# A change to a kernel

A Trainium2 kernel in raw Bass. Each change is traced through the code before it is run; then its result is given, and at the end why.

## The inputs

From the reference program:

~~~python
D_MODEL = 1024
BATCH = 1
SEQ = 256
DEPTH = 2
GRID_W = 64
CTX_LEN = 256
N_EVEN = (DEPTH + 1) // 2
N_ODD = DEPTH // 2
RMS_EPS = 1e-6
POOL_WIDTH = D_MODEL // 2
POOL_WINDOWS = (2, 4, 8, 16)
POOL_GROUP = POOL_WIDTH // len(POOL_WINDOWS)
HG_WIDTH = D_MODEL // 2
HG_HEAD_DIM = 128
HG_HEADS = HG_WIDTH // HG_HEAD_DIM
HG_CHUNK = 64
AB_IN = POOL_WIDTH + 5 * HG_WIDTH
AB_MIX = POOL_WIDTH + HG_WIDTH
ATT_HEAD_DIM = 128
ATT_HEADS = D_MODEL // ATT_HEAD_DIM
ATT_KV_HEADS = 2
ATT_GROUP = ATT_HEADS // ATT_KV_HEADS
ATT_IN = (ATT_HEADS + 2 * ATT_KV_HEADS) * ATT_HEAD_DIM
Q_BLOCK = 128
ROPE_THETA = 10000.0
FFN_HIDDEN = ((8 * D_MODEL + 3 * 256 - 1) // (3 * 256)) * 256
F32 = jnp.float32
CHUNK = 64
D_PLE = 256
N_EVEN_2 = (DEPTH + 1) // 2
N_ODD_2 = DEPTH // 2
D_FF = 2816
A_HEADS = 8
A_KV_HEADS = 2
A_GROUP = A_HEADS // A_KV_HEADS
A_HEAD_DIM = 64
A_WIDTH = A_HEADS * A_HEAD_DIM
A_KV_WIDTH = A_KV_HEADS * A_HEAD_DIM
A_WINDOW = 128
B_WIDTH = 512
B_BLOCKS = 8
def setup_inputs(seed=0):
    out = dict(first_inputs(seed))
    for name, value in second_inputs(seed + 1).items():
        if name != "x":
            out[name + "_2"] = value
    return out
def setup_inputs(seed=0):
    import zlib
    import numpy as np
    out = dict(_drawn_inputs(seed))
    spreads = {}
    factors = {'norm_g': 3.676,
     'hg_lower': 8.0,
     'hg_onorm_g': 8.0,
     'att_qnorm_g': 8.0,
     'att_knorm_g': 8.0,
     'ple_bg_2': 8.0,
     'a_sinks_2': 8.0,
     'b_conv_b_2': 4.898,
     'b_ba_2': 64.0,
     'b_bx_2': 45.448,
     'c_norm_g_2': 25.493}
    for name, (base, spread) in spreads.items():
        noise = np.random.default_rng([zlib.crc32(name.encode()), seed]).standard_normal(out[name].shape)
        drawn = base * np.exp(spread * noise) if base else spread * noise
        out[name] = jnp.asarray(drawn.astype(out[name].dtype))
    for name, factor in factors.items():
        out[name] = (out[name] * factor).astype(out[name].dtype)
    return out
~~~

## The kernel

This version passes the check below. Parts that the changes do not touch are left out, as marked.

~~~python
from contextlib import ExitStack
import numpy as np
import concourse.bass as bass
from concourse import mybir
F32 = mybir.dt.float32
F32R = mybir.dt.float32r
U8 = mybir.dt.uint8
ALU = mybir.AluOpType
ACT = mybir.ActivationFunctionType
AX = mybir.AxisListType
P = 128
D = 1024
DT = D // P
T = 256
T2 = 2 * T
# ... lines 16 to 58 left out
    def mark(self, name, key=None, by=1):
        self.raised[name] = self.raised.get(name, 0) + by
        self.marks[name, key] = self.raised[name]
        return by
    def at(self, name, key=None):
        return 1 if self.counts is None else self.counts[name, key]
class Order:
    def __init__(self, sem):
        self.sem, self.n = sem, 0
    def step(self):
        self.n += 1
        return 1
def bc(ap, shape):
    return ap.broadcast_to(shape)
def build(nc, stream, small, xt, consts, masks, extra, out, counts=None, stop=None, dbg=None):
    with ExitStack() as stack:
        sb = lambda name, shape, dt=F32: stack.enter_context(nc.sbuf_tensor(name, shape, dt))
        S = Signals(nc, stack, counts)
# ... lines 77 to 86 left out
        H = sb("H", [P, DT, T2])
        SQ_R = same_place("SQ_r", [P, DT, T2])
        SQ = sb("SQ", [P, DT, T2])
        RI = sb("RI", [P, T2])
        SM = sb("SM", [P, SMALL_COLS])
        CO = sb("CO", [P, 4 * P])
# ... lines 93 to 99 left out
        PS = stack.enter_context(nc.psum_tensor("PS", [P, 8, 512], F32))
        IDENT, ONES, ROPE, CAUSAL = (CO[:, i * P:(i + 1) * P] for i in range(4))
# ... lines 102 to 119 left out
        def arena(at, *shape, of=AR):
            n = int(np.prod(shape))
            assert at + n <= ARENA_COLS
            v = of[:, at:at + n]
            if len(shape) == 1:
                return v
            names = "abcd"[:len(shape)]
            return v.rearrange(f"p ({' '.join(names)}) -> p {' '.join(names)}",
                               **{c: s for c, s in zip(names, shape)})
# ... lines 129 to 163 left out
        def pe_norm(pe, tag, cols, bank=None):
# ... lines 165 to 178 left out
        def pe_ada_rows(pe, g):
# ... lines 180 to 183 left out
            for c in range(2):
                n = ada_chunk(g) + c
                need_chunk(pe, n)
                for k in range(DT):
                    strip = slice(32 * (k % 4), 32 * (k % 4) + 32)
# ... lines 189 to 191 left out
        def pe_ada_turn(pe, b):
# ... lines 193 to 195 left out
            turned = PS[:, bank, at:at + 8 * n].rearrange("p (g j s) -> p g j s", j=4, s=2)
            for j in range(4):
                ins = pe.matmul(turned[:, :, j, :], MODROW[:, b % 2, j * P:(j + 1) * P], SEL[:, 0:2 * n].rearrange("p (g s) -> p g s", s=2),
# ... lines 199 to 205 left out
        def pe_chunk_split(pe, tag, i, bank):
            pe.wait_ge(split_lo, SPLIT_BASE[tag] + i + 1)
            for j in range(2):
                o = PS[:, bank, j * T:(j + 1) * T]
                for k in range(DT):
                    w = slice(k * 256 + j * P, k * 256 + (j + 1) * P)
# ... lines 212 to 216 left out
        def pe_chunks_as_features_come(pe, tag, chunks, banks):
            for i in chunks:
                pe.wait_ge(split_lo, SPLIT_BASE[tag] + i + 1)
            for k in range(DT):
                if k % 2 == 0:
                    pe.wait_ge(S["x_lo"], S.at("x_lo", (tag, k // 2)))
                for i, bank in zip(chunks, banks):
                    for j in range(2):
                        o = PS[:, bank, j * T:(j + 1) * T]
                        w = slice(k * 256 + j * P, k * 256 + (j + 1) * P)
# ... lines 227 to 232 left out
        def pe_chunk_split_wide(pe, i, bank, stay):
            pe.wait_ge(split_lo, SPLIT_BASE["mix0_in"] + i + 1)
            w_hi, w_lo = W0_HI[i % 3], RING_R[:, (START["mix0_in"] + i) % SLOTS, :]
            for j in range(NCH if stay else 2):
                o = PS[:, bank + j // 2, (j % 2) * 256:(j % 2 + 1) * 256] if stay else PS[:, bank + j, :]
                for k in range(DT):
                    w = slice(k * 256, (k + 1) * 256) if stay else slice(k * 256 + j * P, k * 256 + (j + 1) * P)
                    ts = slice(j * P, (j + 1) * P) if stay else BOTH
# ... lines 241 to 263 left out
        def pe_ffn(pe, tag, turn=None, sums=None):
# ... lines 265 to 268 left out
            def gate_up(i, step, steps, r):
                for half in range(2):
                    n = n0 + i + half
                    need_split(r, i + half)
                    if half:
# ... lines 274 to 276 left out
                    for j in range(2):
                        bank = (6, 4)[half] + j
                        for k in range(DT):
                            w = slice(k * 256 + j * P, k * 256 + (j + 1) * P)
                            w_hi, w_lo = w_hi_of(tag, i + half)[:, w], RING_R[:, n % SLOTS, w]
# ... lines 282 to 284 left out
            def down(d, i, last, r):
                n = n0 + i
                need_split(r, i)
                for t in range(2):
                    for h in range(2):
                        o = PS[:, 2 * t + h, :]
                        for f in range(2):
                            w = slice(f * D + h * 512, f * D + (h + 1) * 512)
                            w_hi, w_lo = w_hi_of(tag, i)[:, w], RING_R[:, n % SLOTS, w]
                            ts = slice(t * P, (t + 1) * P)
# ... lines 295 to 328 left out
        def sp_load(sp, n, i, wait, slot):
            if wait is not None:
# ... lines 331 to 343 left out
        def act_rinv(act, order, tag, cols, eps, bank=None):
            bank = norm_bank(cols) if bank is None else bank
# ... lines 346 to 349 left out
        def act_squares(act, tag, src, cols, after=None):
# ... lines 351 to 366 left out
        def act_split_chunk(act, tag, i, r=0, turns=0, free=None):
            n = START[tag] + i
            act.wait_ge(arrived[n % SLOTS], turns * 16 + 16 * (n // SLOTS + 1))
            act.wait_ge(multiplied, r + (START[tag] + max(i - 2, 0) if free is None else free))
            act.activation(w_hi_of(tag, i), ring[:, n % SLOTS, :], ACT.Identity).then_inc(split_hi, 1)
        def dve_split_chunk(dve, tag, i, r=0):
            n = START[tag] + i
            dve.wait_ge(split_hi, r + (SPLIT_BASE[tag] + i + 1))
            dve.tensor_tensor(RING_R[:, n % SLOTS, :], ring[:, n % SLOTS, :], w_hi_of(tag, i), ALU.subtract).then_inc(split_lo, 1)
        def dve_split_half_chunk(dve, order, tag, i, half):
            n, cs = START[tag] + i, slice(half * 1024, (half + 1) * 1024)
            dve.wait_ge(split_hi, SPLIT_BASE[tag] + i + 1)
            ins = dve.tensor_tensor(RING_R[:, n % SLOTS, cs], ring[:, n % SLOTS, cs], w_hi_of(tag, i)[:, cs], ALU.subtract)
            if half:
# ... lines 381 to 387 left out
        def dve_split_first(dve, tag):
            for i in range(3):
                dve_split_chunk(dve, tag, i)
        def act_split_input(act, tag, x, done, after=None):
# ... lines 392 to 401 left out
        def act_ffn(act, order, tag, between=None):
# ... lines 403 to 410 left out
            def low_part(it, up, steps=0, r=0):
# ... lines 412 to 415 left out
                act.activation(out[:, it % 2, :].rearrange("p (j t) -> p j t", j=2), PS[:, bank:bank + 2, T:T2], ACT.Identity).then_inc(ffn_low, 1)
# ... lines 417 to 420 left out
            def step(it, steps=0, r=0, turns=0):
                low_part(it, 0, steps, r)
                splits((3 * it + 2,), r, turns)
                silu(it, steps)
                low_part(it, 1, steps, r)
                splits((3 * it + 3, 3 * it + 4), r, turns)
# ... lines 427 to 438 left out
        def dve_ffn(dve, tag, add=None, modulate=None):
# ... lines 440 to 460 left out
            for i in (3, 4):
                dve_split_chunk(dve, tag, i)
            if add:
                add()
            def step(it, steps=0, r=0):
                gate = GATE[:, it % 2, :].rearrange("p (j t) -> p j t", j=2)
                dve.wait_ge(ffn_low, steps * 2 + (2 * FFN_INDEX[tag] * (FF_STEPS - 1) + 2 * it - 1))
                dve.tensor_tensor(gate, gate, PS[:, 6:8, 0:T], ALU.add).then_inc(ffn_gate_taken, 1)
                dve_split_chunk(dve, tag, 3 * it + 2, r)
                gating(it, steps, r)
                for i in range(3 * it + 3, min(3 * it + 5, FF_CHUNKS)):
                    dve_split_chunk(dve, tag, i, r)
# ... lines 473 to 479 left out
        def dve_scale_output(dve, order, tag, nxt, src, cols, gain, shift, out, signal):
            dve.wait_ge(S["rinv"], S.at("rinv", tag))
            r = bc(RI[:, cols].unsqueeze(1), [P, 2, T])
# ... lines 483 to 495 left out
        def dve_modulate(dve, order, tag, s, g, sh, nxt=None):
# ... lines 497 to 516 left out
        def pe_turn_tokens(pe, tag, tok, banks):
            for t in range(2):
# ... lines 519 to 523 left out
                for k in range(DT):
                    ins = pe.transpose(PS[:, banks[k // 2], (k % 2) * T + t * P:(k % 2) * T + (t + 1) * P], tok[:, t, k * P:(k + 1) * P], IDENT)
# ... lines 526 to 550 left out
        def dve_add_turned(dve, order, tag, banks, g, s, nxt=None):
# ... lines 552 to 575 left out
        def take_modulation(dve, order, bank, lo, hi):
            dve.tensor_tensor(MOD[:, lo:hi, :], PS[:, bank, 0:2 * (hi - lo)].rearrange("p (a b) -> p a b", b=2),
                              bc(sm("ada_b")[:, lo:hi].unsqueeze(2), [P, hi - lo, 2]), ALU.add).then_inc(order.sem, order.step())
            dve.wait_ge(order.sem, order.n)
        def fold_modulation(dve, order, layer, kinds):
            ng = lambda i: bc(sm("norm_g")[:, layer * 32 + i * 8:layer * 32 + (i + 1) * 8].unsqueeze(2), [P, DT, 2])
# ... lines 582 to 593 left out
        Q = arena(0, HEADS, T2)
        GS = arena(2048, HEADS, T2)
        CAT0 = arena(0, DT, T2)
        K2 = arena(4096, 2, HEADS * T2)
        B2 = arena(8192, 2, HEADS * T2)
        V = arena(12288, NCH, 512)
        A = arena(14336, HEADS, T2)
# ... lines 601 to 606 left out
        KSUM = arena(20736, HEADS, T2)
# ... lines 608 to 613 left out
        def pe_mix0(pe):
# ... lines 615 to 630 left out
            for i, (lv, d) in enumerate(STEPS):
# ... lines 632 to 636 left out
                for h in range(HEADS):
                    for c in range(NCH):
                        o = h * T2 + c * P
# ... lines 640 to 648 left out
            for d in range(2):
                for j in range(3):
# ... lines 651 to 655 left out
                    for h in range(HEADS):
                        ins = pe.transpose(PS[:, d * 3 + j if d * 3 + j < 4 else d * 3 + j - 4, h * P:(h + 1) * P],
                                           E2[:, d, h * T2 + ORD[d][j] * P:h * T2 + (ORD[d][j] + 1) * P], IDENT)
# ... lines 659 to 670 left out
            for h in range(HEADS):
                for c in range(NCH):
                    o = PS[:, h, c * P:(c + 1) * P]
                    terms = [(V[:, c, h * P:(h + 1) * P], A[:, h, c * P:(c + 1) * P])]
                    for d in range(2):
                        j = ORD[d].index(c)
                        if j:
                            terms.append((ST[:, d, j - 1, h * P:(h + 1) * P], W2[:, d, h * T2 + c * P:h * T2 + (c + 1) * P]))
# ... lines 679 to 710 left out
        def act_mix0(act, order):
            n0 = START["mix0_in"]
            dests = {6: Q[:, 0:2, :], 7: Q[:, 2:4, :], 8: GS[:, 0:2, :], 9: GS[:, 2:4, :]}
            for i in range(4):
                d, h = i // 2, (i % 2) * 2
                dests[i] = K2[:, d, h * T2:(h + 2) * T2].rearrange("p (a b) -> p a b", a=2)
# ... lines 717 to 769 left out
        def dve_mix0(dve, order):
            n0 = START["mix0_in"]
            def forget(d):
                for h in range(HEADS):
# ... lines 774 to 776 left out
                    k = K2[:, d, h * T2:(h + 1) * T2]
# ... lines 778 to 781 left out
            def keys_and_sums(d):
# ... lines 783 to 785 left out
                for h in range(HEADS):
                    bh = b[:, h * T2:(h + 1) * T2]
# ... lines 788 to 795 left out
            for i in range(12):
                if i + 3 < 12:
                    dve_split_chunk(dve, "mix0_in", i + 3)
# ... lines 799 to 823 left out
            ident4 = bc(IDENT.unsqueeze(1), [P, NCH, P])
# ... lines 825 to 865 left out
            for d in range(2):
                dve.wait_ge(S["exp_last"], S.at("exp_last", d))
                for j in range(3):
# ... lines 869 to 871 left out
                    else:
                        dve.wait_ge(S["state"], S.at("state", (d, j - 1)))
                        for h in range(HEADS):
                            hs = slice(h * P, (h + 1) * P)
# ... lines 876 to 890 left out
        def pool_mix0(pool, order):
# ... lines 892 to 895 left out
            for g in range(HEADS):
# ... lines 897 to 910 left out
                pool.tensor_tensor(at(src, 0, T), at(src, 0, T), bc(INVC[:, g, :].unsqueeze(1), [P, 2, T]), ALU.mult).then_inc(order.sem, order.step())
# ... lines 912 to 914 left out
            for i, (lv, d) in enumerate(STEPS):
# ... lines 916 to 920 left out
                n = HEADS * T2 // (2 * hb)
                ref = bc(halves(b, lv, d)[:, :, (0 if d else hb - 1):(1 if d else hb)], [P, n, hb])
                pool.tensor_tensor(halves(e, lv, d), ref, halves(b, lv, d), ALU.subtract).then_inc(order.sem, order.step())
                pool.tensor_tensor(halves(e, lv, 1 - d), halves(b, lv, 1 - d), ref, ALU.subtract).then_inc(S["level_exponents"], S.mark("level_exponents", i))
            for d in range(2):
                pool.wait_ge(S["level_operands"], S.at("level_operands", len(STEPS) - 2 + d))
                b = B2[:, d, :].rearrange("p (n c) -> p n c", c=P)
                last = bc(b[:, :, (0 if d else P - 1):(1 if d else P)], [P, HEADS * NCH, P])
# ... lines 929 to 931 left out
        KR = arena(2048, AKV, T2)
        VV = arena(3072, NCH, AKV * P)
        RN = arena(4096, 6, T2)
        COS, SIN = arena(7168, T), arena(7424, T)
        RT = arena(7680, 2, T)
        HSQ = arena(16384, 6, T2)
        AHEAD, PROB_BUFS = 2, 4
        SCORE_BANKS1 = [3, 4, 1, 2]
        PR = arena(13568, PROB_BUFS, T2)
# ... lines 941 to 946 left out
        def pe_mix1(pe):
# ... lines 948 to 956 left out
            pe_chunk_tokens_move(pe, n0 + 4, H, BOTH, 0, T2)
# ... lines 958 to 977 left out
            def values(i):
# ... lines 979 to 982 left out
                for st in range(NCH):
                    ins = pe.transpose(PS[:, 5 + i % 2, st * P:(st + 1) * P], PR[:, i % PROB_BUFS, st * P:(st + 1) * P], IDENT)
                ins.then_inc(S["turned"], S.mark("turned", i))
# ... lines 986 to 1010 left out
        def act_mix1(act, order):
# ... lines 1012 to 1031 left out
            def exps(i):
                act.wait_ge(S["neg_max"], S.at("neg_max", i))
                if i >= PROB_BUFS:
                    act.wait_ge(S["turned"], S.at("turned", i - PROB_BUFS))
# ... lines 1036 to 1039 left out
            for i in range(UNITS):
                act.wait_ge(S["turned"], S.at("turned", i))
# ... lines 1042 to 1048 left out
        def dve_mix1(dve, order):
# ... lines 1050 to 1059 left out
            cos, sin = (bc(a.unsqueeze(1), [P, 2, T]) for a in (COS, SIN))
# ... lines 1061 to 1115 left out
        def pe_layernorm(pe, tag, tok=TOK):
            for first in (0, 4):
                for t in range(2):
                    pe.wait_ge(S["normed"], S.at("normed", (tag, t if first == 0 else 1)))
                    pe.wait_ge(S["token_high"], S.at("token_high", (tag, t if first == 0 else 1)))
                    for k in range(first, first + 4):
                        ins = pe.transpose(turned_at(k)[:, t * P:(t + 1) * P], tok[:, t, k * P:(k + 1) * P], IDENT)
# ... lines 1123 to 1149 left out
        def dve_layernorm(dve, order, tag, g, nxt):
# ... lines 1151 to 1169 left out
            dve_split_chunk(dve, nxt, 0)
            if ffn:
                dve_split_half_chunk(dve, order, nxt, 1, 0)
            else:
                dve_split_chunk(dve, nxt, 1)
# ... lines 1175 to 1198 left out
            if nxt.startswith("ple"):
                dve_split_chunk(dve, f"{nxt}b", 0)
            else:
                dve_split_chunk(dve, nxt, 2)
# ... lines 1203 to 1241 left out
        def dve_ple(dve, order, l):
# ... lines 1243 to 1248 left out
            dve_split_chunk(dve, f"ple{l}b", 1)
# ... lines 1250 to 1252 left out
            if l == 2:
                dve_split_chunk(dve, "ffn4", 0)
            add(2)
            if l == 2:
                dve_split_chunk(dve, "ffn4", 1)
                dve_split_input(dve, "ffn4", XL, (0,))
            add(3)
            if l == 2:
                dve_split_input(dve, "ffn4", XL, (1, 2, 3))
                dve_split_chunk(dve, "ffn4", 2)
# ... lines 1263 to 1282 left out
        def pe_mix2(pe):
# ... lines 1284 to 1286 left out
            for k in range(DT):
                if k % 2 == 0:
                    pe.wait_ge(S["x_lo"], S.at("x_lo", ("mix2_in", k // 2)))
                for i, j, bank in ((0, 0, 0), (1, 0, 1), (1, 1, 1)):
                    w = slice(k * 256 + j * P, k * 256 + (j + 1) * P)
# ... lines 1292 to 1296 left out
                w = slice(k * 256 + P, (k + 1) * 256)
                w_hi, w_lo = w_hi_of("mix2_in", 0)[:, w], RING_R[:, n0 % SLOTS, w]
                for t in range(2):
                    o, ts = PS[:, 0, T + t * P:T + (t + 1) * P], slice(t * P, (t + 1) * P)
# ... lines 1301 to 1324 left out
            for h in range(WH):
# ... lines 1326 to 1328 left out
                for c in range(3):
                    ins = pe.transpose(PS[:, SCORE_BANKS[h % 4], c * P:(c + 1) * P], SC[:, h, c * P:(c + 1) * P], IDENT)
# ... lines 1331 to 1390 left out
        def dve_mix2(dve, order):
# ... lines 1392 to 1399 left out
            for i in range(3, 7):
                dve_split_chunk(dve, "mix2_in", i)
# ... lines 1402 to 1426 left out
            sink = bc(sm("sinks").unsqueeze(2), [P, WH, 2])
# ... lines 1428 to 1436 left out
            for tt in range(2):
                s = blocks(SC)[tt]
                ins = dve.tensor_tensor(s, s, bc(DENW[:, :, tt:tt + 1], [P, WH, s.shape[2]]), ALU.mult)
# ... lines 1440 to 1469 left out
        DH, LV3 = 8, LEVELS
        QKV = arena(0, 24, T)
        QD, KD3, VD = QKV[:, 0:8, :], QKV[:, 8:16, :], QKV[:, 16:24, :]
        ZS = arena(6144, DH, T)
        RN3 = SQ
        XI, XT, XTF = arena(8192, 16, 64), arena(9216, 16, 64), arena(10240, 16, P)
        QG, KBG = QD, SQ[:, 4:8, :].rearrange("p a (b n) -> p (a b) n", n=T)
        DM, EG = (SQ[:, 2 * i:2 * i + 2, :].rearrange("p a (b n) -> p (a b) n", n=T) for i in range(2))
        SPREAD_BANKS = (6, 7, 4, 5)
        first_tile = lambda i: 16 - 8 * (i // 4) + 2 * (i % 4)
        AT = arena(20480, DH, T)
        ROWS = arena(22528, 2, T)
        GROW, BROW = ROWS[0:DH, 0, :], ROWS[0:DH, 1, :]
# ... lines 1483 to 1488 stand in the diff
        TOP, LOWER = slice(0, 64), slice(64, P)
        INNER = LV3 - 1
        VB, KDEC = (H[:, 4 * i:4 * i + 4, :].rearrange("p a (b n) -> p (a b) n", b=4) for i in range(2))
        OD = arena(0, DH, T)
        ST3 = arena(16384, DH * P)
        RV = arena(18432, 2, DH * P)
        NEGL = X[:, 0:4, CTX]
        def unit(i):
            return i // 4, slice((i % 4) * P, (i % 4 + 1) * P)
        def pe_mix3(pe):
            n0 = START["mix3_in"]
            pe_chunks_as_features_come(pe, "mix3_in", (0, 1), (0, 1))
# ... lines 1501 to 1505 left out
            def turn_side(i, src, bank):
                for u in range(4 * (i % 4), 4 * (i % 4) + 4):
                    ins = pe.transpose(PS[:, bank, unit(u)[1]], src[:, u // 2, (u % 2) * P:(u % 2 + 1) * P], IDENT)
                ins.then_inc(S["side_turned"], S.mark("side_turned", i))
            for i in range(2, 12):
                if i >= 6:
                    pe.wait_ge(S["conv3"], S.at("conv3", i - 6))
                pe_chunk_split(pe, "mix3_in", i, i % 6)
                if i == 4:
                    pe.wait_ge(S["rows3"], S.at("rows3"))
                    for c in range(2):
                        for j, src in enumerate((GROW, BROW, W8[0:DH, 0, :])):
                            ins = pe.transpose(PS[:, 7, (3 * c + j) * DH:(3 * c + j + 1) * DH], src[:, c * P:(c + 1) * P], IDENT[0:DH, 0:DH])
                    ins.then_inc(S["cols3"], S.mark("cols3"))
                if 5 <= i < 9:
                    pe.wait_ge(S["conv_silu"], S.at("conv_silu", i - 5))
                    if i > 5:
                        pe.wait_ge(S["side_taken"], S.at("side_taken", i - 6))
                    turn_side(i - 5, VD, 6)
            def z_chunk(i):
# ... lines 1526 to 1529 left out
                pe_chunk_split(pe, "mix3_in", i, 2 + i % 2)
            def head_sums(us):
                for j, u in enumerate(us):
# ... lines 1533 to 1535 left out
                    elif j == 0:
                        pe.wait_ge(S["side_taken"], S.at("side_taken", 3))
# ... lines 1538 to 1542 left out
            def spread(h):
# ... lines 1544 to 1547 left out
                pe.matmul(PS[:, SPREAD_BANKS[h % 4], :], bc(IDENT[0:DH, h:h + 1], [DH, P]), ROWS[0:DH, :, :], start=True, stop=True).then_inc(S["row_spread"], S.mark("row_spread", h))
            def head_products(h):
                pe.wait_ge(S["q_normed"], S.at("q_normed", 3))
                if h >= 2:
                    pe.wait_ge(S["kk_taken"], S.at("kk_taken", h - 2))
                for c in range(2):
                    cs = slice(c * P, (c + 1) * P)
                    pe.matmul(PS[:, h % 2, cs], KD3[:, h, cs], KD3[:, h, cs], start=True, stop=True)
                for c in range(2):
                    cs = slice(c * P, (c + 1) * P)
                    ins = pe.matmul(PS[:, h % 2, T + c * P:T + (c + 1) * P], KD3[:, h, cs], QD[:, h, cs], start=True, stop=True)
                ins.then_inc(S["kk"], S.mark("kk", h))
# ... lines 1560 to 1568 left out
                head_products(h)
                spread(h + 2)
            z_chunk(14)
            for h in range(4, 6):
                head_products(h)
                spread(h + 2)
# ... lines 1575 to 1583 stand in the diff
                        pe.wait_ge(S["inverse"], S.at("inverse", (lv - 1, g)))
                        pe.wait_ge(S["product_taken"], S.at("product_taken", (lv - 1, g)))
# ... lines 1586 to 1600 stand in the diff
                    for h in range(DH):
                        for half in (TOP, LOWER) if lv < INNER - 1 else (TOP,):
                            ins = pe.matmul(PS[half, 2 + g, h * 64:(h + 1) * 64], XT[half, g * DH + h, :], ZT[half, g * DH + h, :], start=True, stop=True,
                                            tile_position=(half.start, half.start))
                    ins.then_inc(S["increments3"], S.mark("increments3", (lv, g, 0)))
                    for h in range(DH):
                        for half in (TOP, LOWER):
                            ins = pe.matmul(PS[half, 4 + g, h * 64:(h + 1) * 64], ZT[half, g * DH + h, :], XT[half, g * DH + h, :], start=True, stop=True,
                                            tile_position=(half.start, half.start))
                    ins.then_inc(S["increments3"], S.mark("increments3", (lv, g, 1)))
            for g in range(2):
                pe.wait_ge(S["inverse"], S.at("inverse", (INNER - 1, g)))
                pe.wait_ge(S["product_taken"], S.at("product_taken", (INNER - 1, g)))
                for h in range(DH):
                    ins = pe.matmul(PS[LOWER, g, h * 64:(h + 1) * 64], L21[TOP, g, h, :], XI[TOP, g * DH + h, :], start=True, stop=True,
                                    tile_position=(0, 64))
                ins.then_inc(S["product"], S.mark("product", (INNER, g)))
            pe.wait_ge(S["side_taken"], S.at("side_taken", 7))
            for g in range(2):
                pe.wait_ge(S["product_taken"], S.at("product_taken", (INNER, g)))
                pe.wait_ge(S["inverse"], S.at("inverse", (INNER - 1, g, "turned")))
                for h in range(DH):
                    ins = pe.matmul(PS[TOP, 6 + g, h * 64:(h + 1) * 64], ZT[LOWER, g * DH + h, :], XTF[LOWER, g * DH + h, 64:P], start=True, stop=True,
# ... lines 1624 to 1626 left out
            for c in range(2):
                for q in range(2):
                    hs = range(4 * q, 4 * q + 4)
                    col = lambda h: slice((h % 4) * P, (h % 4 + 1) * P)
# ... lines 1631 to 1636 left out
                    pe.wait_ge(S["inverse"], S.at("inverse", (INNER, c, "turned")))
# ... lines 1638 to 1641 left out
                for q in range(2):
                    hs = range(4 * q, 4 * q + 4)
                    col = lambda h: slice((h % 4) * P, (h % 4 + 1) * P)
                    pe.wait_ge(S["new_values_taken"], S.at("new_values_taken", (c, q)))
                    if (c, q) == (0, 1):
                        pe.wait_ge(S["inverse"], S.at("inverse", (INNER, 1, "turned")))
                    for h in hs:
                        o = PS[:, 4 + h // 2, (h % 2) * T + c * P:(h % 2) * T + (c + 1) * P]
                        v = RV[:, 1, h * P:(h + 1) * P]
                        if c:
                            pe.matmul(o, ST3[:, h * P:(h + 1) * P], QG[:, h, P:T], start=True, stop=False)
                        ins = pe.matmul(o, v, AT[:, h, c * P:(c + 1) * P], start=not c, stop=True)
                    if c == 0:
                        for h in hs:
                            ins = pe.matmul(PS[:, q, col(h)], KDEC[:, 2 * h, :], RV[:, 1, h * P:(h + 1) * P], start=True, stop=True)
# ... lines 1657 to 1665 left out
        def act_mix3(act, order):
            n0 = START["mix3_in"]
            act_split_chunk(act, "mix3_in", 3)
            act.wait_ge(S["logits"], S.at("logits"))
            act.activation(BROW, PS[0:DH, 7, 0:T], ACT.Sigmoid).then_inc(S["beta3"], S.mark("beta3"))
            act.activation(W8[0:DH, 1, :], PS[0:DH, 7, T:T2], ACT.Identity, bias=sm("dt_bias")[0:DH, :]).then_inc(order.sem, order.step())
# ... lines 1672 to 1682 left out
            def take_side(i, dst, col, bank):
                act.wait_ge(S["cols_taken"], S.at("cols_taken"))
                act.wait_ge(S["side_turned"], S.at("side_turned", i))
                for u in range(4 * (i % 4), 4 * (i % 4) + 4):
                    ins = act.activation(dst[:, u, :], PS[:, bank, unit(u)[1]], ACT.Identity,
                                         scale=COLS[:, u % 2, col, u // 2:u // 2 + 1])
                    if u % 4 < 3:
                        ins.then_inc(order.sem, order.step())
                ins.then_inc(S["side_taken"], S.mark("side_taken", i))
            for i in range(12):
                if i:
                    act_split_chunk(act, "mix3_in", i + 3)
# ... lines 1695 to 1697 left out
                if 5 <= i < 9:
                    take_side(i - 5, VB, 1, 6)
# ... lines 1700 to 1711 left out
            for h in range(DH):
                act.wait_ge(S["row_spread"], S.at("row_spread", h))
                if h >= 4:
                    act.wait_ge(S["kk_taken"], S.at("kk_taken", h - 4))
                bank = PS[:, SPREAD_BANKS[h % 4], :]
                act.activation(EG[:, h % 4, :], bank[:, 0:T], ACT.Exp).then_inc(S["row_exp"], S.mark("row_exp", h))
                for c in range(2):
                    ins = act.activation(DM[:, h % 4, c * P:(c + 1) * P], bank[:, c * P:(c + 1) * P], ACT.Relu,
                                         scale=-1.0, bias=COLS[:, c, 0, h:h + 1])
                    if c == 0:
                        ins.then_inc(order.sem, order.step())
                ins.then_inc(S["differences"], S.mark("differences", h))
                act.wait_ge(S["differences"], S.at("differences", h))
                act.wait_ge(order.sem, order.n)
                act.activation(DM[:, h % 4, :], DM[:, h % 4, :], ACT.Exp, scale=-1.0).then_inc(S["decays"], S.mark("decays", h))
                if h == 1:
# ... lines 1728 to 1745 stand in the diff
                    if c:
                        act.wait_ge(S["rhs3"], S.at("rhs3", 1))
                    act.activation(RV[:, 1, q * 512:(q + 1) * 512], PS[:, 2 + q, :], ACT.Identity).then_inc(S["new_values_taken"], S.mark("new_values_taken", (c, q)))
                if c == 0:
                    for u in range(4):
                        zs = flat(ZS[:, 2 * u:2 * u + 2, :])
# ... lines 1752 to 1762 left out
        def pool_mix3(pool):
            pool.wait_ge(S["ln_out"], S.at("ln_out", ("ffn4", GROUPS - 1)))
            pool.wait_ge(S["x_hi"], S.at("x_hi", ("mix3_in", GROUPS - 1)))
# ... lines 1766 to 1769 left out
            need_product(pool, START["mix3_in"] + 15)
            pool.memset(XTF[LOWER, :, 0:64], 0.0).then_inc(S["zeros"], S.mark("zeros", "corner"))
        def dve_mix3(dve, order):
            n0 = START["mix3_in"]
            def decay_rows():
# ... lines 1775 to 1784 left out
                for c in range(2):
                    cs = slice(c * P, (c + 1) * P)
                    dve.tensor_tensor_scan(GROW[:, cs], W8[0:DH, 1, cs], W8[0:DH, 3, cs], 0.0, ALU.mult, ALU.add).then_inc(order.sem, order.step())
                    dve.wait_ge(order.sem, order.n)
                last = bc(GROW.rearrange("p (c t) -> p c t", c=2)[:, :, P - 1:P], [DH, 2, P])
                dve.tensor_tensor(W8[0:DH, 0, :].rearrange("p (c t) -> p c t", c=2), last,
                                         GROW.rearrange("p (c t) -> p c t", c=2), ALU.subtract).then_inc(S["left3"], S.mark("left3"))
            for i in range(12):
# ... lines 1793 to 1802 left out
                        x = PS[:, i % 6, t * T:(t + 1) * T]
                        ins = dve.scalar_tensor_tensor(out=QKV[:, m, lag:], in0=x[:, 0:T - lag], scalar=sm("c_conv")[:, j * 24 + m:j * 24 + m + 1],
                                                       in1=QKV[:, m, lag:], op0=ALU.mult, op1=ALU.add)
                        if (j, t) == (0, 1):
                            ins.then_inc(S["conv3"], S.mark("conv3", i))
                        else:
                            ins.then_inc(order.sem, order.step())
# ... lines 1810 to 1815 stand in the diff
            for u in (4, 5, 6, 7, 0, 1, 2, 3):
                dve.wait_ge(S["head_rinv"], S.at("head_rinv", ("delta", u)))
                x = QKV[:, 2 * u:2 * u + 2, :]
                r = RN3[:, u, :].rearrange("p (a b) -> p a b", a=2)
                if u < 4:
                    dve.scalar_tensor_tensor(out=x, in0=x, scalar=QUERY_SCALE, in1=r, op0=ALU.mult, op1=ALU.mult).then_inc(S["q_normed"], S.mark("q_normed", u))
                else:
                    dve.tensor_tensor(x, x, r, ALU.mult).then_inc(S["k_normed"], S.mark("k_normed", u - 4))
            causal = bc(CAUSAL.unsqueeze(1), [P, 2, P])
# ... lines 1825 to 1833 stand in the diff
                dve.wait_ge(order.sem, order.n)
                dve.wait_ge(S["differences"], S.at("differences", h))
                dve.tensor_tensor(KBG[:, h, :], KBG[:, h, :], bank[:, T:T2], ALU.mult).then_inc(order.sem, order.step())
                dve.wait_ge(S["decays"], S.at("decays", h))
# ... lines 1838 to 1852 stand in the diff
            by64 = lambda ap: ap.rearrange("p (h n) -> p h n", n=64)
            group = lambda g: slice(g * DH, (g + 1) * DH)
            def mask(lv, g):
                if lv:
                    dve.wait_ge(S["product"], S.at("product", (lv - 1, g)))
                m = bc(NEGL[:, lv // 4, (lv % 4) * 64:(lv % 4 + 1) * 64].unsqueeze(1), [P, DH, 64])
# ... lines 1859 to 1885 stand in the diff
                    half = slice(0, P) if lv < INNER - 1 else TOP
                    dve.tensor_tensor(XI[half, group(g), :], XI[half, group(g), :], by64(PS[half, 2 + g, :]), ALU.add).then_inc(S["inverse"], S.mark("inverse", (lv, g)))
                    dve.wait_ge(S["increments3"], S.at("increments3", (lv, g, 1)))
                    dve.wait_ge(S["inverse"], S.at("inverse", (lv - 1, g, "turned")))
                    if lv < INNER - 1:
                        dve.tensor_tensor(XT[:, group(g), :], XT[:, group(g), :], by64(PS[:, 4 + g, :]), ALU.add).then_inc(S["inverse"], S.mark("inverse", (lv, g, "turned")))
                    else:
                        dve.tensor_tensor(XTF[TOP, group(g), 0:64], XT[TOP, group(g), :], by64(PS[TOP, 4 + g, :]), ALU.add).then_inc(order.sem, order.step())
                        dve.tensor_tensor(XTF[LOWER, group(g), 64:P], XT[LOWER, group(g), :], by64(PS[LOWER, 4 + g, :]), ALU.add).then_inc(S["inverse"], S.mark("inverse", (lv, g, "turned")))
            for g in range(2):
                dve.wait_ge(S["increments3"], S.at("increments3", (INNER, g, 1)))
                dve.wait_ge(order.sem, order.n)
                dve.tensor_copy(XTF[TOP, group(g), 64:P], by64(PS[TOP, 6 + g, :])).then_inc(S["inverse"], S.mark("inverse", (INNER, g, "turned")))
# ... lines 1899 to 1901 left out
            for q in range(2):
                dve.wait_ge(S["recalled"], S.at("recalled", q))
                dve.wait_ge(S["side_taken"], S.at("side_taken", 3))
# ... lines 1905 to 1922 left out
        go = lambda part: stop is None or PARTS.index(part) <= PARTS.index(stop)
        def dve_rest(dve, order):
# ... lines 1925 to 1927 left out
            for i, c in enumerate((ALPHA, 2 * ALPHA)):
                dve.tensor_scalar(SCALED_IDENT[i], IDENT, c, None, ALU.mult).then_inc(S["selector"], S.mark("selector", ("scaled", i)))
            dve_mix1(dve, order)
            for i in range(2):
                dve_split_chunk(dve, "ffn1_lat", i)
# ... lines 1933 to 1935 left out
            dve_split_chunk(dve, "ffn1_lat", 2)
            dve_ffn(dve, "ffn1_lat")
            for i in range(2):
                dve_split_chunk(dve, "ffn2", i)
            dve_rms_tokens(dve, order, "ffn1_lat", 0, LOW, TOK1[0], need_tokens(dve, "ffn1_lat", "ffn1_lat", FFN_LAST))
            dve_add_turned(dve, order, "ffn1_lat", TURN_BANKS, LAYER1 + G_FFNOUT, 0, "ffn2")
            dve_split_chunk(dve, "ffn2", 2)
# ... lines 1943 to 2092 left out
        def _(dve):
# ... lines 2094 to 2097 left out
            for q in range(4):
                strip = slice(32 * q, 32 * q + 32)
                dve.tensor_copy(SEL[strip, :], IDENT[strip, strip]).then_inc(S["selector"], S.mark("selector", q))
# ... lines 2101 to 2115 left out
            for s in (0, 1):
                dve.wait_ge(S["rinv"], S.at("rinv", ("mix0", s)))
                r = bc(RI[:, STREAM[s]].unsqueeze(1), [P, 2, T])
# ... lines 2119 to 2137 left out
            for i in range(3):
                dve_split_chunk(dve, "mix0_in", i)
# ... lines 2140 to 2144 left out
            for i in range(2):
                dve_split_chunk(dve, "ffn0_lat", i)
# ... lines 2147 to 2150 left out
            dve_split_chunk(dve, "ffn0_lat", 2)
# ... lines 2152 to 2154 left out
            for i in range(2):
                dve_split_chunk(dve, "ffn0_ctx", i)
            dve_rms_tokens(dve, order, "ffn0_lat", 0, LOW, TOK1[0], need_tokens(dve, "ffn0_lat", "ffn0_lat", FFN_LAST))
            dve_split_chunk(dve, "ffn0_ctx", 2)
# ... lines 2159 to 2200 left out
    order = [g[0], u[0]]
# ... lines 2202 to 2204 left out
def shape_constants():
# ... lines 2206 to 2217 left out
    for lv in range(LEVELS):
# ... lines 2219 to 2233 left out
    for half, (at, keys) in enumerate(((0, P), (P, T))):
        q, k = np.arange(P)[:, None] + half * P, np.arange(keys)[None, :]
# ... lines 2236 to 2239 left out
    for lv in range(LEVELS - 1):
# ... lines 2241 to 2245 left out
def lay_out(inputs):
# ... lines 2247 to 2272 left out
    parts["mix3_in"] = chunks_in(g["c_w_in_2"][0][:, :4096])[[8, 9, 10, 11, 4, 5, 6, 7, 0, 1, 2, 3, 12, 13, 14, 15]]
# ... lines 2274 to 2277 left out
    put = lambda name, a: small.__setitem__((slice(0, a.shape[0]), SMALL[name]), a.reshape(a.shape[0], -1))
# ... lines 2279 to 2298 left out
    xt = x.reshape(T2, DT, P).transpose(2, 1, 0)
# ... lines 2300 to 2324 left out
~~~

## The check

Each version is built for the chip and then run in the instruction-level simulator with its race detector on. The run must end, and the outputs must be finite and agree with the reference within bounds. A version can fail by a data race, a semaphore race, a deadlock, NaN or inf, wrong values, a read of memory that it has not written, or a refusal by the build. The simulator fills memory that was never written with NaN and refuses most reads of bytes that still belong to an earlier tile. The race detector takes semaphore waits and drains, with what follows from them, as order. Queue order serves between TensorE's matmuls and transposes, except in the row-tile case below; on another engine it does not order a compute instruction's write after an earlier compute instruction's read, whatever the distance. It also counts as data races, when nothing orders them, two engines on one PSUM bank and 32-partition quadrant, reads included; two matmuls from different row tiles of one tiling mode into one bank and quadrant; and two Pool instructions in which different Q7 cores both read or both write the same 16 partitions, the cores being counted from each operand's start partition. A wait on an engine's compute instruction covers its earlier compute instructions. Most reads of SBUF or PSUM bytes last written under another tensor's name are refused, padding included.

## Change 1, to the kernel above

~~~diff
--- before.py
+++ after.py
@@ -1483,6 +1483,7 @@
         W8 = arena(23040, 4, T)
         COLS = arena(24064, 2, 3, DH)
         NA = TMP[0:DH, 0:2]
+        DIAG = arena(24128, 64)
         LTC, L21 = arena(18432, 2, DH, 64), arena(19456, 2, DH, 64)
         LTF = [arena(23552 + T * i, T) for i in range(2)]
         ZT, CT = (SQ[:, 2 * i:2 * i + 2, :].rearrange("p a (b n) -> p (a b) n", n=64) for i in range(2))
@@ -1575,9 +1576,13 @@
             z_chunk(15)
             for h in range(6, 8):
                 head_products(h)
-            pe.wait_ge(S["kk_taken"], S.at("kk_taken", 7))
+            turn_side(4, KD3, 6)
             pe.wait_ge(S["z_taken"], S.at("z_taken", 15))
             for lv in range(INNER):
+                first_bank = 0 if lv else 2
+                if lv == 1:
+                    turn_side(5, KD3, 7)
+                    pe.wait_ge(S["kk_taken"], S.at("kk_taken", 7))
                 for g in range(2):
                     pe.wait_ge(S["masked_l"], S.at("masked_l", (lv, g)))
                     if lv:
@@ -1586,15 +1591,14 @@
                     for h in range(DH):
                         for half in (TOP, LOWER):
                             rhs = XI[half, g * DH + h, :] if lv else IDENT[half, half]
-                            ins = pe.matmul(PS[half, g, h * 64:(h + 1) * 64], CT[half, g * DH + h, :], rhs, start=True, stop=True,
+                            ins = pe.matmul(PS[half, first_bank + g, h * 64:(h + 1) * 64], CT[half, g * DH + h, :], rhs, start=True, stop=True,
                                             tile_position=(half.start, half.start))
                     ins.then_inc(S["product"], S.mark("product", (lv, g)))
                 if lv == 0:
                     continue
-                if lv < 5:
-                    if lv > 2:
-                        pe.wait_ge(S["side_taken"], S.at("side_taken", lv + 1))
-                    turn_side(3 + lv, KD3, 6 + lv % 2)
+                if lv < 3:
+                    pe.wait_ge(S["side_taken"], S.at("side_taken", lv + 3))
+                    turn_side(5 + lv, KD3, 5 + lv)
                 for g in range(2):
                     pe.wait_ge(S["product_taken"], S.at("product_taken", (lv, g)))
                     pe.wait_ge(S["inverse"], S.at("inverse", (lv - 1, g, "turned")))
@@ -1728,18 +1732,19 @@
                     act_split_chunk(act, "mix3_in", 15)
                 if h % 2:
                     take_z(12 + h // 2)
+            take_side(4, KDEC, 2, 6)
             for lv in range(LV3):
                 for g in range(2):
                     act.wait_ge(S["product"], S.at("product", (lv, g)))
                     if 1 < lv:
                         act.wait_ge(S["increments3"], S.at("increments3", (lv - 1, g, 1)))
-                    gs, bank = slice(g * DH, (g + 1) * DH), PS[:, g, :].rearrange("p (h n) -> p h n", n=64)
+                    gs, bank = slice(g * DH, (g + 1) * DH), PS[:, g if lv else 2 + g, :].rearrange("p (h n) -> p h n", n=64)
                     if lv < INNER:
                         act.activation(ZT[:, gs, :], bank, ACT.Identity).then_inc(S["product_taken"], S.mark("product_taken", (lv, g)))
                     else:
                         act.activation(ZT[LOWER, gs, :], bank[LOWER], ACT.Identity, scale=-1.0).then_inc(S["product_taken"], S.mark("product_taken", (lv, g)))
-                if 0 < lv < 5:
-                    take_side(3 + lv, KDEC, 2, 6 + lv % 2)
+                if lv < 3:
+                    take_side(5 + lv, KDEC, 2, 6 + (5 + lv) % 2)
             for c in range(2):
                 for q in range(2):
                     act.wait_ge(S["new_values"], S.at("new_values", (c, q)))
@@ -1810,6 +1815,9 @@
                 dve_split_chunk(dve, "mix3_in", i + 3)
                 if i == 0:
                     decay_rows()
+                if i == 1:
+                    for half in (TOP, LOWER):
+                        dve.tensor_copy(DIAG[half], IDENT[half, half]).then_inc(order.sem, order.step())
                 if i == 4:
                     dve.wait_ge(S["cols3"], S.at("cols3"))
                     dve.tensor_copy(COLS.rearrange("p c j h -> p (c j h)"), PS[:, 7, 0:6 * DH]).then_inc(S["cols_taken"], S.mark("cols_taken"))
@@ -1825,9 +1833,7 @@
             halves3 = lambda ap: ap.rearrange("p (c t) -> p c t", c=2)
             dve.wait_ge(S["k_normed"], S.at("k_normed", 3))
             dve.wait_ge(S["q_normed"], S.at("q_normed", 3))
-            for h in range(DH):
-                if h == 2:
-                    dve_split_chunk(dve, "mix3_in", 15)
+            def decays(h):
                 dm, eg, bank = DM[:, h % 4, :], EG[:, h % 4, :], PS[:, SPREAD_BANKS[h % 4], :]
                 dve.wait_ge(S["row_exp"], S.at("row_exp", h))
                 dve.tensor_tensor(KBG[:, h, :], KD3[:, h, :], eg, ALU.mult).then_inc(order.sem, order.step())
@@ -1838,15 +1844,25 @@
                 dve.tensor_tensor(halves3(dm), halves3(dm), causal, ALU.mult).then_inc(order.sem, order.step())
                 dve.wait_ge(order.sem, order.n)
                 dve.tensor_tensor(LTF[h % 2], dm, bank[:, T:T2], ALU.mult).then_inc(S["decay_operands"], S.mark("decay_operands", h))
+            def triangles(h):
                 dve.wait_ge(S["decay_operands"], S.at("decay_operands", h))
                 dve.wait_ge(S["kk"], S.at("kk", h))
                 lt, kk = halves3(LTF[h % 2]), halves3(PS[:, h % 2, 0:T])
                 dve.tensor_tensor(LTC[TOP, :, h, :], lt[TOP, :, 0:64], kk[TOP, :, 0:64], ALU.mult).then_inc(order.sem, order.step())
                 dve.tensor_tensor(LTC[LOWER, :, h, :], lt[LOWER, :, 64:P], kk[LOWER, :, 64:P], ALU.mult).then_inc(order.sem, order.step())
+            def rest_of_head(h):
+                lt, kk = halves3(LTF[h % 2]), halves3(PS[:, h % 2, 0:T])
                 dve.tensor_tensor(L21[TOP, :, h, :], lt[TOP, :, 64:P], kk[TOP, :, 64:P], ALU.mult).then_inc(order.sem, order.step())
-                dve.tensor_tensor(QG[:, h, :], QD[:, h, :], eg, ALU.mult).then_inc(order.sem, order.step())
-                dve.tensor_tensor(AT[:, h, :], dm, PS[:, h % 2, T:T2], ALU.mult).then_inc(S["kk_taken"], S.mark("kk_taken", h))
-            dve.wait_ge(S["kk_taken"], S.at("kk_taken", DH - 1))
+                dve.tensor_tensor(QG[:, h, :], QD[:, h, :], EG[:, h % 4, :], ALU.mult).then_inc(order.sem, order.step())
+                dve.tensor_tensor(AT[:, h, :], DM[:, h % 4, :], PS[:, h % 2, T:T2], ALU.mult).then_inc(S["kk_taken"], S.mark("kk_taken", h))
+            decays(0)
+            for h in range(1, DH):
+                if h == 2:
+                    dve_split_chunk(dve, "mix3_in", 15)
+                decays(h)
+                triangles(h - 1)
+                rest_of_head(h - 1)
+            triangles(DH - 1)
             dve.wait_ge(order.sem, order.n)
             dve.wait_ge(S["negm_loaded"], S.at("negm_loaded"))
             by4 = lambda ap: ap.rearrange("p (u t) -> p u t", t=P)
@@ -1859,27 +1875,21 @@
                 dve.tensor_tensor(CT[:, group(g), :], LTC[:, g, :, :], m, ALU.mult).then_inc(S["masked_l"], S.mark("masked_l", (lv, g)))
             for g in range(2):
                 mask(0, g)
+            rest_of_head(DH - 1)
+            diagonal = bc(DIAG.unsqueeze(1), [P, DH, 64])
             for g in range(2):
+                dve.wait_ge(S["masked_l"], S.at("masked_l", (0, g)))
+                dve.tensor_tensor(XT[:, group(g), :], CT[:, group(g), :], diagonal, ALU.add).then_inc(S["inverse"], S.mark("inverse", (0, g, "turned")))
+            dve.wait_ge(order.sem, order.n)
+            for g in range(2):
+                dve.wait_ge(S["inverse"], S.at("inverse", (0, g, "turned")))
+                mask(1, g)
                 dve.wait_ge(S["product_taken"], S.at("product_taken", (0, g)))
-                for half in (TOP, LOWER):
-                    ins = dve.tensor_tensor(XI[half, group(g), :], ZT[half, group(g), :], bc(IDENT[half, half].unsqueeze(1), [64, DH, 64]), ALU.add)
-                    if half is TOP:
-                        ins.then_inc(order.sem, order.step())
-                    else:
-                        ins.then_inc(S["inverse"], S.mark("inverse", (0, g)))
-                dve.wait_ge(S["masked_l"], S.at("masked_l", (0, g)))
-                for half in (TOP, LOWER):
-                    ins = dve.tensor_tensor(XT[half, group(g), :], CT[half, group(g), :], bc(IDENT[half, half].unsqueeze(1), [64, DH, 64]), ALU.add)
-                    if half is TOP:
-                        ins.then_inc(order.sem, order.step())
-                    else:
-                        ins.then_inc(S["inverse"], S.mark("inverse", (0, g, "turned")))
-            dve.wait_ge(order.sem, order.n)
+                dve.tensor_tensor(XI[:, group(g), :], ZT[:, group(g), :], diagonal, ALU.add).then_inc(S["inverse"], S.mark("inverse", (0, g)))
             for lv in range(1, INNER):
-                for g in range(2):
-                    if lv == 1:
-                        dve.wait_ge(S["inverse"], S.at("inverse", (0, g, "turned")))
-                    mask(lv, g)
+                if lv > 1:
+                    for g in range(2):
+                        mask(lv, g)
                 for g in range(2):
                     dve.wait_ge(S["increments3"], S.at("increments3", (lv, g, 0)))
                     dve.wait_ge(S["inverse"], S.at("inverse", (lv - 1, g)))
~~~

### Trace

1. The diff, hunk by hunk.
 - New view `DIAG = arena(24128, 64)`.
 - PE: `turn_side(4, KD3, 6)` moves ahead of level 0. The wait on `kk_taken` 7 moves to `lv == 1`, after `turn_side(5, KD3, 7)`. Level-0 products go to banks 2 and 3. Sides 6 and 7 are turned at levels 1 and 2.
 - ACT: `take_side(4, ...)` comes before the levels and sides 5 to 7 at levels 0 to 2. Level 0 reads bank `2 + g`.
 - DVE: `DIAG` is copied at `i == 1`. The head loop splits into `decays`, `triangles` and `rest_of_head`, skewed by one head. The wait on `kk_taken` DH-1 is removed, and `rest_of_head(7)` runs after both `mask(0, g)`. XT and XI of level 0 use `diagonal`, and `mask(1, g)` moves between them.

2. `DIAG` space. COLS takes 2*3*8 = 48 columns, 24064 to 24111. DIAG takes 24128 to 24191, and LTF ends at 24063, so there is no overlap with these. ARENA_COLS is in left-out lines, as are any earlier users of these columns. Both halves are written by `dve.tensor_copy(DIAG[half], IDENT[half, half])`, each stepping `order.sem`. The reads come after `dve.wait_ge(order.sem, order.n)`, so the bytes are written and waited for. Source and destination partitions agree in each half.

3. Banks 6 and 7 for the sides. Spread h uses SPREAD_BANKS[h % 4], so the last user of bank 6 is h = 4 and of bank 7 is h = 5. Does PE overwrite bank 6 while DVE or ACT still reads it? `head_products(7)` waits on `kk_taken` 5. DVE emits that in trip h = 6, after `decays(4)` and `decays(5)`, and those waited on `row_exp` and `differences` of heads 4 and 5. So both readers of both banks are finished. Side 6 in bank 6 waits for `side_taken` 4, and side 7 in bank 7 for `side_taken` 5. ACT reads side 5 from 6 + 5%2 = 7, side 6 from 6 and side 7 from 7. The bank numbers agree.

4. Banks 2 and 3 at level 0. These held the z chunks (`2 + i % 2`), and `pe.wait_ge(S["z_taken"], S.at("z_taken", 15))` stands before the loop. The `increments3` products of level 1 rewrite bank 2 + g after `product_taken` (1, g), and ACT's level-0 read is earlier on that engine, so it is covered. Level 1 returns to banks 0 and 1, where `kk` lived, after the moved wait on `kk_taken` 7. That closes the banks.

5. Could the skew deadlock? PE's `head_products(2)` needs `kk_taken` 0, so DVE needs `decays(1)`. Its spread(1) is not issued by the printed `spread(h + 2)` calls, and the lines that would issue it are left out. For a middle trip, `head_products(5)` needs `kk_taken` 3, so `decays(4)`, whose spread(4) follows `head_products(2)`. ACT at h = 7 needs `kk_taken` 3, which is also reachable. After the loop, `kk_taken` 7 comes from `rest_of_head(7)`, which has no wait of its own, so PE's wait at level 1 ends. ACT's `take_side(5)` at lv 0 needs only `turn_side(5)`, which PE issues before that wait. No cycle shows in the printed lines.

6. LTF reuse. `decays(h)` rewrites LTF[h % 2], last read by `triangles(h-2)` and the L21 product of `rest_of_head(h-2)`. Those readers step `order.sem` in trip h-1, and the `dve.wait_ge(order.sem, order.n)` just before the LTF write covers them.

7. EG and DM in the ring of four: ACT at h waits on `kk_taken` h-4 before rewriting, which follows the QG read and is carried by the AT read. In the ring this holds. What else occupies these bytes?
 - `DM, EG = (SQ[:, 2 * i:2 * i + 2, :] ... n=T)`: DM is SQ rows 0 and 1, EG is rows 2 and 3, four slots of 256 each.
 - `ZT, CT = (SQ[:, 2 * i:2 * i + 2, :] ... n=64)`: ZT is SQ rows 0 and 1, CT is rows 2 and 3, sixteen blocks of 64 each.
 So ZT lies on DM and CT lies on EG.

8. Head 7 uses slot 3. EG[:, 3, :] is columns 768 to 1023 of the EG/CT kilocolumn. `mask(0, 1)` writes `CT[:, group(1), :]`, blocks 8 to 15, columns 512 to 1023. Only afterwards does `rest_of_head(DH - 1)` run `dve.tensor_tensor(QG[:, h, :], QD[:, h, :], EG[:, h % 4, :], ALU.mult)`. It therefore multiplies by masked triangle values in place of the row exponentials. No wait on `masked_l` (0, 1) stands between that write and this read on DVE. The Trainium skill's Vector engine page says the pipeline drain does not make a same-engine read-after-write safe, though it also measured one intervening DVE op removing the stale read. The L21 product is such an op, so this pair alone would leave at least a certain wrong QG for head 7.

9. The same slot in DM is a cross-engine matter. `rest_of_head(7)` also reads `DM[:, 3, :]`, columns 768 to 1023 of DM/ZT, for AT. ACT at level 0, g = 1 writes `ZT[:, gs, :]`, columns 512 to 1023. What orders them? ACT waits on `product` (0, 1). PE issues that after `z_taken` 15 and `masked_l` (0, 1). DVE raises `masked_l` (0, 1) in `mask(0, 1)`, before `rest_of_head(7)` is issued. PE's wait on `kk_taken` 7 now stands at `lv == 1`, after the level-0 products. ACT's own waits at level 0 reach only PE's products and `side_turned` 4, and `kk_taken` 7 is absent from all of them. So DVE's read of DM[3] and ACT's write of ZT group 1 are unordered. In the earlier code the wait on `kk_taken` DH-1 before the masks, and PE's wait before level 0, both closed this pair.

10. Remaining places. XT of level 0 waits on `masked_l` (0, g). `mask(1, g)` rewrites CT after `product` (0, g) and the "turned" inverse, so both readers are finished. XI waits on `product_taken` (0, g). L21's last write precedes `kk_taken` 7, which PE waits for long before its INNER products. These hold.

11. Weighing. The aliasing of SQ gives two faults: a certain overwrite of EG[3] before QG is formed, and an unordered ACT write against a DVE read of DM[3]. The detector compares accesses by their ordering whatever the timing, and it meets level 0 long before the final outputs are compared. The forecast is a data race on SQ, with wrong values behind it.

Verdict before the run: it fails with a data race (chance of passing: 3 in 100).

### Result

The version failed with a data race.

~~~text
RaceCondition: Single-core race (core 0)
READ(SQ) without proper synchronization with prior op WRITE(SQ) which is DVE instruction #1384, but this READ is only synchronized with DVE instructions through #1382.
Prior Instruction I-13041 : DVE TensorTensor out=[dt.float32@SQ_set+1536:[[4096, 128], [1, 512]]] in=[dt.float32@AR_set+18944:[[24832, 128], [1, 512]], dt.float32@X_set:[[4096, 128], [0, 8], [1, 64]]] op=AluOpType.mult  update:S[masked_l]++1
Current Instruction I-13043 : DVE TensorTensor out=[dt.float32@AR_set+1792:[[24832, 128], [1, 256]]] in=[dt.float32@AR_set+1792:[[24832, 128], [1, 256]], dt.float32@SQ_set+1792:[[4096, 128], [1, 256]]] op=AluOpType.mult  update:S[vector_order]++1
~~~

## Trying a fix

Step 8 found it: I-13041 is `mask(0, 1)`, DVE #1384, at SQ+1536; I-13043 forms QG of head 7 from EG[3] at SQ+1792. The reads must precede `mask(0, 1)`, with an `order.sem` wait between. That order also closes step 9's DM[3] pair through `masked_l` (0, 1).

~~~diff
--- before.py
+++ after.py
@@ -1874,7 +1874,8 @@
                 m = bc(NEGL[:, lv // 4, (lv % 4) * 64:(lv % 4 + 1) * 64].unsqueeze(1), [P, DH, 64])
                 dve.tensor_tensor(CT[:, group(g), :], LTC[:, g, :, :], m, ALU.mult).then_inc(S["masked_l"], S.mark("masked_l", (lv, g)))
-            for g in range(2):
-                mask(0, g)
+            mask(0, 0)
             rest_of_head(DH - 1)
+            dve.wait_ge(order.sem, order.n)
+            mask(0, 1)
             diagonal = bc(DIAG.unsqueeze(1), [P, DH, 64])
             for g in range(2):
~~~

Group 0 of CT covers only EG slots 0 and 1, whose QG reads the earlier wait covers. The new wait covers head 7's QG read before group 1 is written, and `masked_l` (0, 1) now follows the AT read of DM[3], so ACT's ZT write is ordered. The wait needs only DVE work already issued, so it adds no deadlock. The remaining risk is a hidden fault in the early sides 4 and 5 or in DIAG's columns. Chance of passing: 85 in 100.

The patched version passed the check.

The pass confirms that the reported pair is closed; the patched version was not run on a chip. The patch cures the fault and keeps the early level 0 of group 0, but group 1's mask now follows head 7's L21, QG and AT products. "The reads must precede `mask(0, 1)`" holds for EG[3] alone: AT's DM[3] read needs only to precede ACT's ZT write, so a `kk_taken` 7 wait in ACT would also serve.

## Why change 1 failed

The deciding rule, from the message, is that DVE queue order does not order this read after the write. The earlier kernel formed every QG in the head loop and waited on `kk_taken` DH-1 before masking. A wait between the two in the changed order would end the reported race and still leave QG of head 7 wrong, because `mask(0, 1)` has by then replaced EG[3]. A chip should go wrong too, by inference: the intervening L21 product removes the stale read, as the Vector engine page measured, and QD is then multiplied by masked triangles.

The trace in hindsight. The forecast was right in its verdict. Step 11 named two faults. The pair that step 9 took for the race, ACT's write of ZT against the DM[3] read, is not the pair reported. Step 8 found the reported lines and the missing wait, yet filed them as "a certain wrong QG"; the intervening L21 product did not satisfy the checker.

One false phrase in step 9: ACT's waits "reach only PE's products and `side_turned` 4". `take_side` also waits on `cols_taken`; that is raised at `i == 4`, so the gap stands. Step 5's phrase that `take_side(5)` "needs only `turn_side(5)`" leaves out the same wait, and no cycle follows from it.

No run tested step 9's second fault alone. The patched version closes it by issuing AT's read before `mask(0, 1)`.

Steps 2 and 5 left lines unseen. The message's AR row of 24832 leaves room for DIAG, which ends at 24191. Earlier users of its columns, and the line that issues `spread(1)`, are not printed, so on these points the passing run speaks.

To carry over. When a change moves a read later past writes on the same engine, compute the column ranges of every view sharing that buffer. First see that no overlapping write now replaces a value still to be read, which no wait can mend. Then look for an order made by waits, direct or through other engines, for each overlapping pair that includes a write, on DVE as well as across engines.
